# A change to a kernel

A Trainium2 kernel in raw Bass. Each change is traced through the code before it is run; then its result is given, and at the end why.

## The inputs

From the reference program:

~~~python
D_MODEL = 1024
BATCH = 1
SEQ = 256
DEPTH = 2
CTX_LEN = 256
GRID_W = 64
HEAD_DIM = 64
ROPE_THETA = 10000.0
EPS = 1e-6
NEG_INF = -1e30
D_FF = 2816
N_BRANCH = 4
BRANCH_W = 256
WA_Q_HEADS = 4
WA_KV_HEADS = 2
WA_WINDOW = 128
WA_BLOCK = 128
NA_HEADS = 4
NA_ROWS = 8
NA_COLS = 16
NA_QCOLS = 16
NA_KCOLS = 32
GA_Q_HEADS = 4
GA_KV_HEADS = 2
GA_BLOCK = 128
SSM_HEADS = 4
SSM_HEAD_DIM = 64
SSM_GROUPS = 2
SSM_STATE = 128
SSM_CONV = 5
SSM_CHUNK = 128
SSM_INNER = SSM_HEADS * SSM_HEAD_DIM
SSM_CONV_CH = SSM_INNER + 2 * SSM_GROUPS * SSM_STATE
IN_SIZES = (WA_Q_HEADS * HEAD_DIM, WA_KV_HEADS * HEAD_DIM, WA_KV_HEADS * HEAD_DIM,
            NA_HEADS * HEAD_DIM, NA_HEADS * HEAD_DIM, NA_HEADS * HEAD_DIM,
            GA_Q_HEADS * HEAD_DIM, GA_KV_HEADS * HEAD_DIM, GA_KV_HEADS * HEAD_DIM,
            SSM_INNER, SSM_CONV_CH, 2 * SSM_HEADS,
            N_BRANCH * D_MODEL)
kernel_name = 'hybrid_flow_backbone'
~~~

The reference program's inputs, by name, type and shape:

~~~text
x: float32 [1, 256, 1024]
c: float32 [1, 1024]
ctx: float32 [1, 256, 1024]
c_ctx: float32 [1024]
w_mod: float32 [2, 1024, 9216]
b_mod: float32 [2, 9216]
norm_ffn1: float32 [2, 1024]
ffn1_w_gate: float32 [2, 1024, 2816]
ffn1_w_up: float32 [2, 1024, 2816]
ffn1_w_down: float32 [2, 2816, 1024]
norm_mix: float32 [2, 1024]
w_in: float32 [2, 1024, 6920]
b_gate: float32 [2, 4096]
attn_sink: float32 [2, 4]
na_rpb: float32 [2, 4, 15, 31]
qk_norm_q: float32 [2, 64]
qk_norm_k: float32 [2, 64]
ssm_conv_w: float32 [2, 5, 768]
ssm_conv_b: float32 [2, 768]
ssm_dt_bias: float32 [2, 2, 4]
ssm_a_log: float32 [2, 2, 4]
ssm_d: float32 [2, 4]
ssm_norm: float32 [2, 256]
w_branch: float32 [2, 4, 256, 1024]
w_out: float32 [2, 1024, 1024]
norm_ffn2: float32 [2, 1024]
ffn2_w_gate: float32 [2, 1024, 2816]
ffn2_w_up: float32 [2, 1024, 2816]
ffn2_w_down: float32 [2, 2816, 1024]
final_norm: float32 [1024]
~~~

## The kernel

This version passes the check below. Parts that the changes do not touch are left out, as marked.

~~~python
from contextlib import ExitStack
import numpy as np
import concourse.bass as bass
from concourse import mybir
F32 = mybir.dt.float32
F32R = mybir.dt.float32r
ALU = mybir.AluOpType
ACT = mybir.ActivationFunctionType
AX_X = mybir.AxisListType.X
P = 128
LAYERS = 2
D = 1024
DC = D // P
LAT, CTX = 256, 256
TOK = LAT + CTX
FF = 2816
HD = 64
# ... lines 18 to 20 left out
SCALE = HD ** -0.5
# ... lines 22 to 26 left out
MOD_CHUNKS = 9 * DC
# ... lines 28 to 32 left out
V_BMOD, V_NORM, V_BGATE = 0, 72, 96
# ... lines 34 to 86 left out
class Signal:
    def __init__(self, nc, ctx, name, values, by=1):
        self.sem = ctx.enter_context(nc.semaphore(name))
        self.name, self.values, self.by, self.count = name, values, by, 0
    def done(self, ins, step=None):
        ins.then_inc(self.sem, self.by)
        self.count += self.by
        self.values[self.name, step] = self.count
    def mark(self, step):
        self.values[self.name, step] = self.count
    def wait(self, eng, step):
        eng.wait_ge(self.sem, self.values.get((self.name, step), self.by))
class Unit:
    def __init__(self, kind, rows, dmas):
        self.kind, self.rows, self.dmas = kind, rows, dmas
# ... lines 102 to 121 stand in the diff
        unit.slot = u % SLOTS
        count[unit.slot] += 16 * unit.dmas
        unit.loaded = count[unit.slot]
        unit.product = products
        products += unit.kind == "product"
    return units, first
def build(nc, values, x, c, ctx_tokens, c_ctx, w_mod, b_mod, norm_ffn1, ffn1_w_gate, ffn1_w_up, ffn1_w_down,
# ... lines 129 to 131 left out
    units, first = plan_units()
    product_units = [u for u, unit in enumerate(units) if unit.kind == "product"]
    ffn_weights = {1: (ffn1_w_gate, ffn1_w_up, ffn1_w_down), 2: (ffn2_w_gate, ffn2_w_up, ffn2_w_down)}
    with ExitStack() as ctx:
        def sb(name, shape, dt=F32, where=ctx):
            return where.enter_context(nc.sbuf_tensor(name, shape, dt))
        def signal(name, by=1):
            return Signal(nc, ctx, name, values, by)
        X = sb("X", [P, DC, TOK])
        h_hi = sb("h_hi", [P, DC, TOK], F32R)
        h_lo = sb("h_lo", [P, DC, TOK], F32R)
        raw = [sb(f"raw{s}", [P, SLOT_ROWS, P]) for s in range(SLOTS)]
        w_hi = [sb(f"w_hi{s}", [P, SLOT_ROWS, P], F32R) for s in range(2)]
        w_lo = [sb(f"w_lo{s}", [P, SLOT_ROWS, P], F32R) for s in range(2)]
        cst = sb("cst", [P, CONSTS])
        vec1 = sb("vec1", [P, LAYERS, P])
# ... lines 148 to 154 stand in the diff
        wa = sb("wa", [P, 2, TOK])
        wb = sb("wb", [P, 2, TOK])
# ... lines 157 to 163 left out
        gatev = sb("gatev", [P, 3, DC, 2])
# ... lines 165 to 171 left out
        tokb = sb("tokb", [P, 4, 8])
# ... lines 173 to 178 left out
        with ExitStack() as region:
            inner_hi = sb("inner_hi", [P, 8, TOK], F32R, region)
            inner_lo = sb("inner_lo", [P, 8, TOK], F32R, region)
        with ExitStack() as region:
# ... lines 183 to 188 left out
            with ExitStack() as merge:
                y_hi = sb("y_hi", [P, 8, TOK], F32R, merge)
                y_lo = sb("y_lo", [P, 8, TOK], F32R, merge)
        with ExitStack() as region:
            x_in = sb("x_in", [P, 4, D], F32, region)
            pack1 = sb("pack1", [P, LAYERS, P], F32, region)
# ... lines 195 to 200 stand in the diff
            return cst[:, lo:hi]
        def chunk(c):
            return Q[:, QCHUNKS.index(c)] if c in QCHUNKS else K[:, KCHUNKS.index(c)]
        loaded = [ctx.enter_context(nc.semaphore(f"loaded{s}")) for s in range(SLOTS)]
        unit_done = ctx.enter_context(nc.semaphore("unit_done"))
        hi_made = ctx.enter_context(nc.semaphore("hi_made"))
        lo_made = ctx.enter_context(nc.semaphore("lo_made"))
        silu_done = ctx.enter_context(nc.semaphore("silu_done"))
        inner_made = ctx.enter_context(nc.semaphore("inner_made"))
        inner_hi_made = ctx.enter_context(nc.semaphore("inner_hi_made"))
        inner_lo_made = ctx.enter_context(nc.semaphore("inner_lo_made"))
        added = ctx.enter_context(nc.semaphore("added"))
# ... lines 213 to 219 stand in the diff
        bias_loads = signal("bias_loads", 16)
        rows_written = signal("rows_written", 16)
# ... lines 222 to 224 left out
        cond_ready = signal("cond_ready")
        vectors = signal("vectors")
# ... lines 227 to 234 left out
        dve_chain = signal("dve_chain")
# ... lines 236 to 263 left out
        y_made = signal("y_made")
        cleared = signal("cleared")
# ... lines 266 to 272 left out
        scores_flat = scores[:, :, :].rearrange("p a b -> p (a b)")
# ... lines 274 to 298 left out
        add_first = {}
# ... lines 300 to 305 left out
        def _(sp):
            def columns(w, l, col, rows=None, row0=0):
                v = w[l].rearrange("(c p) n -> p c n", p=P)
# ... lines 309 to 335 stand in the diff
                    src = bass.AP(row.tensor, row.offset, [[2 * NA_COLS - 1, 2 * ROWS - 1], [0, GRID_W], [1, P]])
                    rows_written.done(sp.dma_start(bias_rows[l, h], src), "all")
            start_loads.done(sp.dma_start(pack1[0:MOD_CHUNKS, :, :], b_mod.rearrange("l (r c) -> r l c", c=P)))
            for n, w in enumerate((norm_ffn1, norm_mix, norm_ffn2)):
                r = V_NORM + n * DC
# ... lines 341 to 359 left out
            for l in range(LAYERS):
                if l > 0:
                    y_made.wait(sp, (l - 1, 7))
# ... lines 363 to 366 left out
                if l == 0:
                    rows_written.wait(sp, "all")
                for h in range(4):
                    for qr in range(ROWS):
                        t, a = qr // 2, qr % 2
                        src = bass.AP(bias_rows.tensor, bias_rows[l, h, ROWS - 1 - qr, 0, NA_COLS - 1:NA_COLS].offset,
# ... lines 373 to 390 stand in the diff
                            merge_unit(k, 0, 0)
                        with sp.Fori(1, DC) as d:
                            for k in range(4):
                                merge_unit(k, d, d)
# ... lines 395 to 442 stand in the diff
                        before(k)
                    hi, lo = rhs(k)
                    pe.matmul(psum, w_hi[s][:, row0 + k, :], hi, start=(k == 0), stop=False)
                    pe.matmul(psum, w_hi[s][:, row0 + k, :], lo, start=False, stop=False)
                    mm = pe.matmul(psum, w_lo[s][:, row0 + k, :], hi, start=False, stop=(k == rows - 1))
                if signal_it:
                    mm.then_inc(unit_done, 1)
            def h_rhs(n):
                return lambda k: (h_hi[:, k, 0:n], h_lo[:, k, 0:n])
            def sum_squares(key, n):
                for k in range(DC):
# ... lines 454 to 468 stand in the diff
                u0, a0 = first["down", l, ffn, part], add_first[l, (ffn, part)]
                rows = PARTS[part][1]
                last = inner_first[l, ffn, part] + rows
# ... lines 472 to 478 stand in the diff
            for l in range(LAYERS):
                pe.transpose(bank[0][:, l * P:(l + 1) * P], pack1[:, l, :], const("ident"))
            for l in range(LAYERS):
                mm = pe.transpose(bank[0][:, 256 + l * PACK2:256 + (l + 1) * PACK2], pack2[:, l, :], const("ident")[0:PACK2, 0:PACK2])
            pe_start.done(mm, "packs")
            for k in range(DC):
                if k >= 3:
                    start_copied.wait(pe, ("x", k - 3))
                for t in range(4):
                    mm = pe.transpose(bank[1 + k % 3][:, t * P:(t + 1) * P], x_in[:, t, k * P:(k + 1) * P], const("ident"))
# ... lines 489 to 519 stand in the diff
                    pe.matmul(bank[4][0:8, :], wdt_hi[:, k, :], h_hi[:, k, :], start=(k == 0), stop=False)
                    pe.matmul(bank[4][0:8, :], wdt_hi[:, k, :], h_lo[:, k, :], start=False, stop=False)
# ... lines 522 to 557 left out
                def mix(job):
                    br, h, st, _ = tasks[2 * job]
# ... lines 560 to 660 left out
                for g in range(2):
                    squares.wait(pe, (l, "ssm", g))
                    mm = pe.matmul(bank[6][:, 0:n], const("ones"), wa[:, g, 0:n], start=(g == 0), stop=(g == 1))
# ... lines 664 to 687 stand in the diff
                for part in range(len(PARTS)):
                    up(l, 2, part, n)
                    down(l, 2, part, n)
# ... lines 691 to 699 left out
        def _(act):
            def squares_of(key, n, source):
                for k in range(DC):
                    source(k)
                    if k >= 2:
                        sums.wait(act, (key, k - 2))
                    squares.done(act.activation(wa[:, k % 2, 0:n], X[:, k, 0:n], ACT.Square), (key, k))
            def root(key, psum_signal, step, psum, dst, scale):
                psum_signal.wait(act, step)
                roots.done(act.activation(dst, psum, ACT.Sqrt, bias=eps_col[0:psum.shape[0], 0:1], scale=scale), key)
            def norm_block(l, which, n, a_last, mod_i):
                def ready(k):
                    if a_last is None:
                        if k == 0:
                            start_copied.wait(act, ("x", DC - 1))
                    else:
# ... lines 716 to 722 stand in the diff
                        h_made.wait(act, (l, which, k - 2))
                    for st in streams(n):
                        cols = slice(st * LAT, (st + 1) * LAT)
                        ins = act.activation(wb[:, k % 2, cols], wa[:, k % 2, cols], ACT.Identity,
                                             bias=mod[:, 3 * mod_i * DC + k, st:st + 1],
                                             scale=gain[:, mod_i, k, st:st + 1])
                        modulated.done(ins, (l, which, k))
                    modulated.wait(act, (l, which, k))
                    h_hi_made.done(act.activation(h_hi[:, k, 0:n], wb[:, k % 2, 0:n], ACT.Copy), (l, which, k))
# ... lines 732 to 754 stand in the diff
            cleared.wait(act, "all")
            pe_start.wait(act, "packs")
            act_link(act, act.activation(vec1[:, :, :], bank[0][:, 0:2 * P].rearrange("p (l r) -> p l r", l=LAYERS), ACT.Copy))
# ... lines 758 to 763 stand in the diff
                pe_start.wait(act, ("x", k))
                start_copied.done(act.activation(X[:, k, :], bank[1 + k % 3][:, :], ACT.Copy), ("x", k))
# ... lines 766 to 771 stand in the diff
                for part in range(len(PARTS)):
                    up(l, 1, part, TOK)
                    plain_splits(first["down", l, 1, part], DC)
                norm_block(l, "mix", TOK, add_first[l, (1, 2)], 1)
# ... lines 776 to 778 left out
                for c in range(IN_CHUNKS):
                    n = tokens(l, "q") if c in QCHUNKS or c >= SC_ else TOK
                    act.wait_ge(unit_done, u0 + c + 1)
# ... lines 782 to 831 left out
                for t in range(n_tasks + 2):
                    if t < n_tasks:
# ... lines 834 to 842 left out
                        ins = act.activation(probs[:, s, 0:nk], src, ACT.Exp, bias=smax[:, s, 1:2], scale=SCALE, accum_out=smax[:, s, 2:3])
# ... lines 844 to 846 left out
                    if 1 <= t <= n_tasks:
                        s = t - 1
                        _, _, st, qt = tasks[s]
# ... lines 850 to 857 left out
                for h in range(4):
# ... lines 859 to 866 left out
                    for i, s in enumerate((2, 3, 0, 1)):
                        st, j = s // 2, s % 2
                        step = 4 * h + i
# ... lines 870 to 884 left out
                for b, c in enumerate(QCHUNKS):
                    ssm_out.wait(act, (l, 1))
                    y_stored.wait(act, (l, n_tasks // 2 - 1))
# ... lines 888 to 903 stand in the diff
                    if k == 0:
                        act.wait_ge(unit_done, first["out", l])
                    h_hi_made.done(act.activation(h_hi[:, k, 0:n], Q[:, k, 0:n], ACT.Copy), (l, "merged", k))
                plain_splits(first["out", l], DC)
# ... lines 908 to 913 left out
            squares_of(("final", 0), LAT, lambda k: act.wait_ge(added, a_last + k + 1))
            root("final", sums, (("final", 0), DC - 1), bank[6][:, 0:LAT], rstd[:, 0:LAT], 1.0 / D)
            for t in range(2):
                for half in range(2):
                    pe_start.wait(act, ("out", t, half))
                    ins = act.activation(out_rows[:, t, half * 512:(half + 1) * 512], bank[2 * t + half][:, :], ACT.Copy)
                    start_copied.done(ins, ("out", t))
        @block.vector
        def _(dve):
            def link(ins):
                dve_link(dve, ins)
            def split_h(key, n, source, k):
                h_hi_made.wait(dve, (*key, k))
                h_made.done(dve.tensor_tensor(h_lo[:, k, 0:n], source, h_hi[:, k, 0:n].bitcast(F32), ALU.subtract), (*key, k))
            def norm_block(l, which, n):
                key = (l, which)
                roots.wait(dve, key)
                link(dve.reciprocal(rstd[:, 0:n], rstd[:, 0:n]))
                for k in range(DC + 1):
                    if k < DC:
                        if k >= 2:
                            modulated.wait(dve, (l, which, k - 2))
                        normed.done(dve.tensor_tensor(wa[:, k % 2, 0:n], X[:, k, 0:n], rstd[:, 0:n], ALU.mult), (l, which, k))
                    if k >= 1:
                        split_h(key, n, wb[:, (k - 1) % 2, 0:n], k - 1)
# ... lines 939 to 957 stand in the diff
                            dve.tensor_tensor(inner_lo[:, at_chunk, 0:n], wb[:, b:b + 1, 0:n],
                                              inner_hi[:, at_chunk, 0:n].bitcast(F32), ALU.subtract).then_inc(inner_lo_made, 1)
                turns(dve, PARTS[part][1] // 2, body)
            def add_block(l, name, u0, n, gate_i):
                for d in range(DC):
                    dve.wait_ge(unit_done, u0 + d + 1)
                    for st in streams(n):
                        cols = slice(st * LAT, (st + 1) * LAT)
                        ins = dve.scalar_tensor_tensor(out=X[:, d, cols], in0=bank[4 + d % 2][:, cols], scalar=gatev[:, gate_i, d, st:st + 1],
# ... lines 967 to 972 stand in the diff
                    for half in range(2):
                        rows = slice(half * HD, (half + 1) * HD)
                        head = 4 * l + 2 * g + half
                        ins = dve.tensor_copy(skip_w[rows, l, g:g + 1], skip_all[rows, head:head + 1])
            link(ins)
            for l in range(LAYERS):
                last_layer = l == LAYERS - 1
                nq = tokens(l, "q")
# ... lines 981 to 1005 stand in the diff
                u0 = first["in", l]
                for c in range(IN_CHUNKS):
                    split_lo(dve, units[u0 + c].product + 2)
# ... lines 1009 to 1028 left out
                for i, c in enumerate((AQ, AQ + 1, AK, CQ, CQ + 1, CK)):
# ... lines 1030 to 1033 left out
                    ins = dve.tensor_tensor(rstd[:, 0:LAT], bank[6 + i % 2][:, 0:LAT], const("ropes"), ALU.mult)
# ... lines 1035 to 1037 left out
                    ins = dve.tensor_tensor(lat, lat, rstd[:, 0:LAT], ALU.add)
                    prepared.done(ins, (l, "rope", i))
                    prepared.wait(dve, (l, "rope", i))
                for i in range(2):
                    ins = dve.memset(padded[i][:, :, 0:2], 0.0)
                    ins = dve.memset(padded[i][:, :, 2 + LAT:4 + LAT], 0.0)
                pads_cleared.done(ins, l)
                for i in range(6):
# ... lines 1046 to 1051 left out
                    for j in range(CONV):
                        src = padded[i % 2][:, 0:ns, j:j + LAT]
                        w = vec2[:, l, V_CONVW + 6 * j + i:V_CONVW + 6 * j + i + 1]
                        if j == 0:
                            ins = dve.tensor_scalar(acc, src, w, None, ALU.mult)
# ... lines 1057 to 1120 left out
                def weigh(h, i):
# ... lines 1122 to 1124 left out
                    step = 4 * h + i
# ... lines 1126 to 1156 left out
                for g in range(2):
                    ssm_out.done(dve.scalar_tensor_tensor(out=chunk(Z + g)[:, 0:nq], in0=chunk(Z + g)[:, 0:nq], scalar=vec2[:, l, V_SNORM + g:V_SNORM + g + 1],
                                                          in1=rstd[:, 0:nq], op0=ALU.mult, op1=ALU.mult), (l, g))
                for b, c in enumerate(QCHUNKS):
                    y_hi_made.wait(dve, (l, b))
                    y_made.done(dve.tensor_tensor(y_lo[:, b, 0:nq], chunk(c)[:, 0:nq], y_hi[:, b, 0:nq].bitcast(F32), ALU.subtract), (l, b))
# ... lines 1163 to 1172 stand in the diff
                        work = wb[:, k % 2:k % 2 + 1, 0:nq]
                        branch = bank[4 + k][:, 0:nq].unsqueeze(1)
                        gate = wa[:, k % 2:k % 2 + 1, 0:nq]
# ... lines 1176 to 1182 stand in the diff
                                dve.wait_ge(branch_added, d * 3 + (3 * l * DC + k - 1))
                            dve.tensor_tensor(merged, merged, work, ALU.add).then_inc(branch_added, 1)
                turns(dve, DC, merge_turn)
# ... lines 1186 to 1194 left out
            link(dve.reciprocal(rstd[:, 0:LAT], rstd[:, 0:LAT]))
            for k in range(DC):
                normed.done(dve.scalar_tensor_tensor(out=X[:, k, 0:LAT], in0=X[:, k, 0:LAT], scalar=vec2[:, 0, V_FIN + k:V_FIN + k + 1],
                                                     in1=rstd[:, 0:LAT], op0=ALU.mult, op1=ALU.mult), ("final", k))
        @block.gpsimd
# ... lines 1200 to 1206 stand in the diff
        'ffn2_w_up', 'ffn2_w_down', 'final_norm']
_OUTS = [((1, LAT, D), 'float32')]
def kernel(**inputs):
# ... lines 1210 to 1216 left out
    for _ in range(2):
        nc = _bacc.Bacc("TRN2", target_bir_lowering=False, num_devices=1)
        args = [nc.dram_tensor(n, a.shape, _mybir.dt.from_np(a.dtype), kind="ExternalInput").ap() for n, a in arrays.items()]
        for i, (shape, dtype) in enumerate(_OUTS):
            args.append(nc.dram_tensor(f"out_{i}_dram", shape, _mybir.dt.from_np(_np.dtype(dtype)), kind="ExternalOutput").ap())
# ... lines 1222 to 1224 left out
~~~

## The check

Each version is built for the chip and then run in the instruction-level simulator with its race detector on. The run must end, and the outputs must be finite and agree with the reference within bounds. A version can fail by a data race, a semaphore race, a deadlock, NaN or inf, wrong values, a read of memory that it has not written, or a refusal by the build. The simulator fills memory that was never written with NaN and refuses most reads of bytes that still belong to an earlier tile.

## Change 1, to the kernel above

~~~diff
--- before.py
+++ after.py
@@ -102,20 +102,30 @@
 SLOTS = 4
 SLOT_ROWS = 10
 PARTS = [(0, 8), (8, 8), (16, 6)]
+MOD_FIRST = 28
+MOD_AT = {(0, 1, 0): (0, 28), (0, 1, 1): (0, 44), (0, 1, 2): (0, 60),
+          (0, 2, 0): (1, 0), (0, 2, 1): (1, 16), (0, 2, 2): (1, 32),
+          (1, 1, 0): (1, 44), (1, 1, 2): (1, 60)}
+MOD_EARLY = 3 * DC
 def plan_units():
     units, first = [], {}
     def stage(name, n, kind, rows, dmas=1):
         first[name] = len(units)
         units.extend(Unit(kind, rows, dmas) for _ in range(n))
     for l in range(LAYERS):
-        stage(("mod", l), MOD_CHUNKS, "mod", DC)
+        if l == 0:
+            stage("mod", MOD_FIRST, "mod", DC)
         for ffn in (1, 2):
             if ffn == 2:
                 stage(("in", l), IN_CHUNKS, "product", DC)
                 stage(("merge", l), 4 * DC, "product", DC + 2, 2)
                 stage(("out", l), DC, "product", DC)
             for part, (_, n) in enumerate(PARTS):
-                stage(("up", l, ffn, part), 2 * n, "product", DC)
+                first["up", l, ffn, part] = len(units)
+                for _ in range(2 * n):
+                    if (l, ffn, part) in MOD_AT:
+                        units.append(Unit("mod", DC, 1))
+                    units.append(Unit("product", DC, 1))
                 stage(("down", l, ffn, part), DC, "product", n)
     count, products = [0] * SLOTS, 0
     for u, unit in enumerate(units):
@@ -148,7 +158,8 @@
         vec2 = sb("vec2", [P, LAYERS, PACK2])
         skip_all = sb("skip_all", [P, LAYERS * 4])
         skip_w = sb("skip_w", [P, LAYERS, 2])
-        cact = sb("cact", [P, DC, 2])
+        cact = sb("cact", [P, DC, 32])
+        mod_row = sb("mod_row", [P, TOK])
         mod = sb("mod", [P, MOD_CHUNKS, 2])
         gain = sb("gain", [P, 3, DC, 2])
         rstd = sb("rstd", [P, TOK])
@@ -195,6 +206,7 @@
             pack2 = sb("pack2", [PACK2, LAYERS, P], F32, region)
             out_rows = sb("out_rows", [P, 2, D], F32, region)
         bias_rows = nc.dram_tensor("bias_rows", (LAYERS, 4, 2 * ROWS - 1, GRID_W, P), F32, kind="Internal").ap()
+        mod_rows = nc.dram_tensor("mod_rows", (LAYERS, 2, 4, MOD_CHUNKS * P), F32, kind="Internal").ap()
         bank = [ctx.enter_context(nc.psum_tensor(f"bank{b}", [P, TOK], F32)) for b in range(8)]
         def const(name):
             lo, hi = CONST_COLS[name]
@@ -213,7 +225,10 @@
         gate_done = ctx.enter_context(nc.semaphore("gate_done"))
         gated = ctx.enter_context(nc.semaphore("gated"))
         branch_added = ctx.enter_context(nc.semaphore("branch_added"))
-        mod_done = ctx.enter_context(nc.semaphore("mod_done"))
+        mod_copied = ctx.enter_context(nc.semaphore("mod_copied"))
+        mod_stored = ctx.enter_context(nc.semaphore("mod_stored"))
+        mod_loads = signal("mod_loads", 16)
+        mod_turned = signal("mod_turned")
         start_loads = signal("start_loads", 16)
         pack_loads = signal("pack_loads", 16)
         layer_loads = signal("layer_loads", 16)
@@ -309,27 +324,27 @@
                 if rows is not None:
                     v = v[:, row0:row0 + rows, :]
                 return v[:, :, bass.ds(col, P)]
-            def load(u, i, period, *sources):
+            def load(u, i, per, *sources):
                 unit = units[u]
                 if u >= SLOTS or not isinstance(i, int):
                     old = units[u - SLOTS] if isinstance(i, int) else unit
                     if old.kind == "mod":
-                        sp.wait_ge(unit_done, u - SLOTS + 1 + i * period)
+                        sp.wait_ge(unit_done, u - SLOTS + 1 + i * per[0])
                     else:
-                        n = units[u - SLOTS].product if isinstance(i, int) else unit.product - SLOTS
-                        sp.wait_ge(lo_made, n + 1 + i * period)
+                        n = old.product if isinstance(i, int) else unit.product - SLOTS * per[1] // per[0]
+                        sp.wait_ge(lo_made, n + 1 + i * per[1])
                 for rows, src in sources:
                     sp.dma_start(raw[unit.slot][:, rows[0]:rows[1], :], src).then_inc(loaded[unit.slot], 16)
             def stage(u0, n, source):
                 for j in range(SLOTS):
-                    load(u0 + j, 0, 0, *source(j))
+                    load(u0 + j, 0, (0, 0), *source(j))
                 turns = (n - SLOTS) // SLOTS
                 if turns > 0:
                     with sp.Fori(1, turns + 1) as i:
                         for j in range(SLOTS):
-                            load(u0 + j, i, SLOTS, *source(i * SLOTS + j))
+                            load(u0 + j, i, (SLOTS, SLOTS), *source(i * SLOTS + j))
                 for j in range(SLOTS * (turns + 1), n):
-                    load(u0 + j, 0, 0, *source(j))
+                    load(u0 + j, 0, (0, 0), *source(j))
             for l in range(LAYERS):
                 for h in range(4):
                     row = na_rpb[l, h, NA_ROWS - ROWS, 0:1]
@@ -373,18 +388,15 @@
                                       [[P - 1, GRID_W], [GRID_W * P, ROWS], [1, GRID_W]])
                         bias_loads.done(sp.dma_start(
                             nbias[a * GRID_W:(a + 1) * GRID_W, h, t, :].rearrange("p (r c) -> p r c", r=ROWS), src), l)
-                stage(first["mod", l], MOD_CHUNKS, lambda j: [((0, DC), columns(w_mod, l, j * P))])
+                if l == 0:
+                    stage(first["mod"], MOD_FIRST, lambda j: [((0, DC), columns(w_mod, 0, j * P))])
                 for ffn in (1, 2):
                     wg, wu, wd = ffn_weights[ffn]
                     if ffn == 2:
                         stage(first["in", l], IN_CHUNKS, lambda j: [((0, DC), columns(w_in, l, j * P))])
-                        def gate_source(j):
-                            if isinstance(j, int):
-                                d, k = j // 4, j % 4
-                            return d, k
                         u0 = first["merge", l]
                         def merge_unit(k, d, i):
-                            load(u0 + k, i, SLOTS,
+                            load(u0 + k, i, (SLOTS, SLOTS) if not isinstance(i, int) else (0, 0),
                                  ((0, DC), columns(w_in, l, GATE_COL + k * D + d * P)),
                                  ((DC, DC + 2), w_branch[l, k].rearrange("(c p) n -> p c n", p=P)[:, :, bass.ds(d * P, P)]))
                         for k in range(4):
@@ -395,48 +407,60 @@
                         stage(first["out", l], DC, lambda j: [((0, DC), columns(w_out, l, j * P))])
                     for part, (c0, n) in enumerate(PARTS):
                         u0 = first["up", l, ffn, part]
-                        def pair(i, j, chunk_col, turn):
-                            w = (wg, wu)[j % 2]
-                            load(u0 + j, turn, SLOTS, ((0, DC), columns(w, l, chunk_col)))
-                        for j in range(SLOTS):
-                            pair(0, j, (c0 + j // 2) * P, 0)
+                        extra = MOD_AT.get((l, ffn, part))
+                        step = 2 if extra else 1
+                        def turn_loads(i, per):
+                            for j in range(4):
+                                if extra:
+                                    load(u0 + 2 * j, i, per, ((0, DC), columns(w_mod, extra[0], i * (4 * P) + (extra[1] + j) * P)))
+                                load(u0 + step * j + step - 1, i, per,
+                                     ((0, DC), columns((wg, wu)[j % 2], l, i * (2 * P) + (c0 + j // 2) * P)))
+                        turn_loads(0, (0, 0))
                         with sp.Fori(1, n // 2) as i:
-                            for j in range(SLOTS):
-                                pair(i, j, (i * 2 + c0 + j // 2) * P, i)
+                            turn_loads(i, (4 * step, 4))
                         stage(first["down", l, ffn, part], DC, lambda j: [((0, n), columns(wd, l, j * P, n, c0))])
             for t in range(2):
                 start_copied.wait(sp, ("out", t))
                 out_stored.done(sp.dma_start(out[0, t * P:(t + 1) * P, :], out_rows[:, t, :]), t)
             out_stored.wait(sp, 1)
-        def split_hi(act, n, i=0, period=0):
+        def split_hi(act, n, i=0, per=(0, 0)):
             if n >= len(product_units):
                 return
             unit = units[product_units[n]]
-            act.wait_ge(loaded[unit.slot], unit.loaded + i * (16 * unit.dmas * period // SLOTS))
+            act.wait_ge(loaded[unit.slot], unit.loaded + i * (16 * unit.dmas * per[0] // SLOTS))
             if n >= 2:
-                act.wait_ge(unit_done, product_units[n - 2] + 1 + i * period)
+                act.wait_ge(unit_done, product_units[n - 2] + 1 + i * per[0])
             act.activation(w_hi[n % 2][:, 0:unit.rows, :], raw[unit.slot][:, 0:unit.rows, :], ACT.Copy).then_inc(hi_made, 1)
-        def split_lo(dve, n, i=0, period=0):
+        def split_lo(dve, n, i=0, per=(0, 0)):
             if n >= len(product_units):
                 return
             unit = units[product_units[n]]
-            dve.wait_ge(hi_made, n + 1 + i * period)
+            dve.wait_ge(hi_made, n + 1 + i * per[1])
             dve.tensor_tensor(w_lo[n % 2][:, 0:unit.rows, :], raw[unit.slot][:, 0:unit.rows, :],
                               w_hi[n % 2][:, 0:unit.rows, :].bitcast(F32), ALU.subtract).then_inc(lo_made, 1)
         def turns(eng, n_turns, body):
-            body(0, 0)
+            body(0)
             if n_turns > 2:
                 with eng.Fori(1, n_turns - 1) as i:
-                    body(i, i)
+                    body(i)
             if n_turns > 1:
-                body(n_turns - 1, n_turns - 1)
-        def at(u0, j, i):
-            return (u0 + 4 * i + j, 0, 0) if isinstance(i, int) else (u0 + j, i, SLOTS)
+                body(n_turns - 1)
+        def at(u0, j, i, step=1):
+            j = step * j + step - 1
+            return (u0 + 4 * step * i + j, 0, (0, 0)) if isinstance(i, int) else (u0 + j, i, (4 * step, 4))
+        def step_of(l, ffn, part):
+            return 2 if (l, ffn, part) in MOD_AT else 1
+        mod_first = {"start": 0}
+        n_mod = MOD_FIRST // 4
+        for key in sorted(MOD_AT):
+            mod_first[key] = n_mod
+            n_mod += PARTS[key[2]][1] // 2
+        mod_first["end"] = n_mod
         @block.tensor
         def _(pe):
-            def product(u, i, period, psum, rows, rhs, before=None, row0=0, signal_it=True):
+            def product(u, i, per, psum, rows, rhs, before=None, row0=0, signal_it=True):
                 unit = units[u]
-                pe.wait_ge(lo_made, unit.product + 1 + i * period)
+                pe.wait_ge(lo_made, unit.product + 1 + i * per[1])
                 s = unit.product % 2
                 for k in range(rows):
                     if before:
@@ -454,15 +478,40 @@
                     squares.wait(pe, (key, k))
                     mm = pe.matmul(bank[6][:, 0:n], const("ones"), wa[:, k % 2, 0:n], start=(k == 0), stop=(k == DC - 1))
                     sums.done(mm, (key, k))
+            def modulation(u, i, per, j, m):
+                unit = units[u]
+                pe.wait_ge(loaded[unit.slot], unit.loaded + i * (16 * per[0] // SLOTS))
+                if j == 0 and m is not None:
+                    pe.wait_ge(mod_copied, m)
+                for k in range(DC):
+                    rows = slice(32 * (k % 4), 32 * (k % 4) + 32)
+                    mm = pe.matmul(bank[7][rows, j * P:(j + 1) * P], cact[:, k, :], raw[unit.slot][:, k, :],
+                                   start=(k < 4), stop=(k >= 4))
+                mm.then_inc(unit_done, 1)
+            def turn_modulation(l, half):
+                mod_loads.wait(pe, (l, half))
+                r0, r1 = ((0, MOD_EARLY), (MOD_EARLY, MOD_CHUNKS))[half]
+                n = r1 - r0
+                pe.wait_ge(mod_copied, MOD_FIRST // 4 if (l, half) == (0, 0) else mod_first[{(0, 1): (0, 2, 0), (1, 0): (1, 1, 0), (1, 1): "end"}[l, half]])
+                for s in range(2):
+                    for j in range(4):
+                        mm = pe.matmul(bank[7][:, s * MOD_CHUNKS + r0:s * MOD_CHUNKS + r1], scores_flat[0:n, (4 * s + j) * P:(4 * s + j + 1) * P],
+                                       const("ident")[0:n, 0:n], start=(j == 0), stop=(j == 3))
+                mod_turned.done(mm, (l, half))
             def up(l, ffn, part, n):
                 u0, c0 = first["up", l, ffn, part], inner_first[l, ffn, part]
-                def body(i, _):
+                step = step_of(l, ffn, part)
+                def body(i):
                     for j in range(4):
+                        if step == 2:
+                            u, ii, per = at(u0, j, i, 2)
+                            m0 = mod_first[l, ffn, part]
+                            modulation(u - 1, ii, per, j, i + m0)
                         if not (isinstance(i, int) and i == 0):
                             read = silu_done if j % 2 == 0 else inner_made
                             pe.wait_ge(read, i * 2 + (c0 + j // 2 - 1))
                         wait_h = part == 0 and isinstance(i, int) and i == 0 and j == 0
-                        product(*at(u0, j, i), bank[j][:, 0:n], DC, h_rhs(n),
+                        product(*at(u0, j, i, step), bank[j][:, 0:n], DC, h_rhs(n),
                                 (lambda k: h_made.wait(pe, (l, ffn, k))) if wait_h else None)
                 turns(pe, PARTS[part][1] // 2, body)
             def down(l, ffn, part, n):
@@ -472,7 +521,7 @@
                 for d in range(DC):
                     if a0 + d >= 2:
                         pe.wait_ge(added, a0 + d - 1)
-                    product(u0 + d, 0, 0, bank[4 + d % 2][:, 0:n], rows, lambda k: (inner_hi[:, k, 0:n], inner_lo[:, k, 0:n]),
+                    product(u0 + d, 0, (0, 0), bank[4 + d % 2][:, 0:n], rows, lambda k: (inner_hi[:, k, 0:n], inner_lo[:, k, 0:n]),
                             (lambda k: pe.wait_ge(inner_lo_made, last - rows + k + 1)) if d == 0 else None)
             start_loads.wait(pe, "all")
             pack_loads.wait(pe, "all")
@@ -489,31 +538,27 @@
                 pe_start.done(mm, ("x", k))
             for l in range(LAYERS):
                 last_layer = l == LAYERS - 1
-                u0 = first["mod", l]
-                cond_ready.wait(pe, "c")
-                if l > 0:
-                    y_made.wait(pe, (l - 1, 7))
-                def mod_turn(i, _):
-                    for j in range(4):
-                        u, ii, period = at(u0, j, i)
-                        unit = units[u]
-                        pe.wait_ge(loaded[unit.slot], unit.loaded + ii * 16)
-                        for k in range(DC):
-                            mm = pe.matmul(bank[7][:, bass.ds(i * 8 + 2 * j, 2)], raw[unit.slot][:, k, :], cact[:, k, :],
-                                           start=(k == 0), stop=(k == DC - 1))
-                        mm.then_inc(unit_done, 1)
-                turns(pe, MOD_CHUNKS // 4, mod_turn)
+                if l == 0:
+                    cond_ready.wait(pe, "c")
+                    cleared.wait(pe, "all")
+                    def mod_turn(i):
+                        for j in range(4):
+                            u, ii, per = at(first["mod"], j, i)
+                            modulation(u, ii, (4, 4) if per[0] else per, j, None if isinstance(i, int) and i == 0 else i)
+                    turns(pe, MOD_FIRST // 4, mod_turn)
+                turn_modulation(l, 0)
                 sum_squares((l, 1), TOK)
                 for part in range(len(PARTS)):
                     up(l, 1, part, TOK)
                     down(l, 1, part, TOK)
+                turn_modulation(l, 1)
                 sum_squares((l, "mix"), TOK)
                 u0 = first["in", l]
                 for c in range(IN_CHUNKS):
                     if c >= 4:
                         projected.wait(pe, (l, c - 4))
                     n = tokens(l, "q") if c in QCHUNKS or c >= SC_ else TOK
-                    product(u0 + c, 0, 0, bank[c % 4][:, 0:n], DC, h_rhs(n),
+                    product(u0 + c, 0, (0, 0), bank[c % 4][:, 0:n], DC, h_rhs(n),
                             (lambda k: h_made.wait(pe, (l, "mix", k))) if c == 0 else None)
                 prepared.wait(pe, (l, "wdt"))
                 for k in range(DC):
@@ -664,24 +709,24 @@
                 prep_done.done(mm, (l, "ssm"))
                 u0 = first["merge", l]
                 g0 = l * 4 * DC
-                def merge_turn(d, _):
+                def merge_turn(d):
                     straight = isinstance(d, int)
                     for k in range(4):
                         if not (straight and d == 0):
                             pe.wait_ge(gated, d * 4 + (g0 + k - 3))
-                        u, ii, period = at(u0, k, d)
+                        u, ii, per = at(u0, k, d)
                         if straight and d == 0 and k == 0:
                             y_made.wait(pe, (l, 7))
-                        product(u, ii, period, bank[4 + k][:, 0:n], 2, lambda c: (y_hi[:, 2 * k + c, 0:n], y_lo[:, 2 * k + c, 0:n]),
+                        product(u, ii, per, bank[4 + k][:, 0:n], 2, lambda c: (y_hi[:, 2 * k + c, 0:n], y_lo[:, 2 * k + c, 0:n]),
                                 row0=DC, signal_it=False)
-                        product(u, ii, period, bank[k][:, 0:n], DC, h_rhs(n))
+                        product(u, ii, per, bank[k][:, 0:n], DC, h_rhs(n))
                 turns(pe, DC, merge_turn)
                 u0, a0 = first["out", l], add_first[l, "out"]
                 for d in range(DC):
                     pe.wait_ge(added, a0 + d - 1)
                     if d == 0:
                         pe.wait_ge(gated, g0 + 4 * DC)
-                    product(u0 + d, 0, 0, bank[4 + d % 2][:, 0:n], DC, h_rhs(n),
+                    product(u0 + d, 0, (0, 0), bank[4 + d % 2][:, 0:n], DC, h_rhs(n),
                             (lambda k: h_made.wait(pe, (l, "merged", k))) if d == 0 else None)
                 n = tokens(l, "ffn2")
                 sum_squares((l, 2), n)
@@ -716,7 +761,7 @@
                         act.wait_ge(added, a_last + k + 1)
                 squares_of((l, which), n, ready)
                 root((l, which), sums, ((l, which), DC - 1), bank[6][:, 0:n], rstd[:, 0:n], 1.0 / D)
-                vectors.wait(act, l)
+                vectors.wait(act, (l, min(mod_i, 1)))
                 for k in range(DC):
                     normed.wait(act, (l, which, k))
                     if k >= 2:
@@ -732,23 +777,30 @@
             def up(l, ffn, part, n):
                 u0, c0 = first["up", l, ffn, part], inner_first[l, ffn, part]
                 n0 = units[u0].product
-                def body(i, _):
+                step = step_of(l, ffn, part)
+                def body(i):
                     straight = isinstance(i, int)
                     for j in range(4):
-                        _, ii, period = at(u0, j, i)
+                        _, ii, per = at(u0, j, i, step)
                         c = c0 + j // 2
                         if j % 2 == 0:
-                            act.wait_ge(unit_done, u0 + j + 1 + i * 4)
+                            act.wait_ge(unit_done, u0 + step * (j + 1) + i * (4 * step))
                             if not (straight and c + 2 * i < 2):
                                 act.wait_ge(inner_made, i * 2 + (c - 1))
                             act.activation(wa[:, (j // 2) % 2, 0:n], bank[j][:, 0:n], ACT.Silu).then_inc(silu_done, 1)
-                        s = n0 + j + 2 + (4 * i if straight else 0)
-                        split_hi(act, s, ii, period)
+                        split_hi(act, n0 + j + 2 + (4 * i if straight else 0), ii, per)
                         if j % 2 == 1:
                             act.wait_ge(inner_made, i * 2 + (c + 1))
                             act.activation(inner_hi[:, bass.ds(i * 2 + j // 2, 1), 0:n], wb[:, (j // 2) % 2:(j // 2) % 2 + 1, 0:n],
                                            ACT.Copy).then_inc(inner_hi_made, 1)
+                    if step == 2:
+                        copy_modulation(u0 + 7 + i * 8, i + mod_first[l, ffn, part])
                 turns(act, PARTS[part][1] // 2, body)
+            def copy_modulation(done, m):
+                act.wait_ge(unit_done, done)
+                if not (isinstance(m, int) and m == 0):
+                    act.wait_ge(mod_stored, m * 32)
+                act.activation(mod_row[:, :], bank[7][:, :], ACT.Copy).then_inc(mod_copied, 1)
             def plain_splits(u0, count):
                 for j in range(count):
                     split_hi(act, units[u0].product + j + 2)
@@ -758,6 +810,7 @@
             start_copied.done(act.activation(vec2[:, :, :], bank[0][:, 256:256 + 2 * PACK2].rearrange("p (l r) -> p l r", l=LAYERS),
                                              ACT.Copy), "packs")
             start_copied.wait(act, "packs")
+            cleared.wait(act, "all")
             act_link(act, act.activation(cact[:, :, 0], vec2[:, 0, V_C:V_C + DC], ACT.Silu))
             cond_ready.done(act.activation(cact[:, :, 1], vec2[:, 0, V_CC:V_CC + DC], ACT.Silu), "c")
             for k in range(DC):
@@ -766,6 +819,7 @@
             for l in range(LAYERS):
                 last_layer = l == LAYERS - 1
                 if l == 0:
+                    turns(act, MOD_FIRST // 4, lambda i: copy_modulation(first["mod"] + 4 + i * 4, i))
                     for s in range(2):
                         split_hi(act, s)
                 norm_block(l, 1, TOK, None if l == 0 else add_first[l - 1, (2, 2)], 0)
@@ -888,16 +942,16 @@
                     y_hi_made.done(act.activation(y_hi[:, b, 0:n], chunk(c)[:, 0:n], ACT.Copy), (l, b))
                 u0 = first["merge", l]
                 n0, g0 = units[u0].product, l * 4 * DC
-                def merge_turn(d, _):
+                def merge_turn(d):
                     straight = isinstance(d, int)
                     for k in range(4):
-                        _, ii, period = at(u0, k, d)
+                        _, ii, per = at(u0, k, d)
                         act.wait_ge(unit_done, u0 + k + 1 + d * 4)
                         if not (straight and d == 0 and k < 2):
                             act.wait_ge(gated, d * 4 + (g0 + k - 1))
                         act.activation(wa[:, k % 2, 0:n], bank[k][:, 0:n], ACT.Sigmoid,
                                        bias=vec1[:, l, bass.ds(d + (V_BGATE + k * DC), 1)]).then_inc(gate_done, 1)
-                        split_hi(act, n0 + k + 2 + (4 * d if straight else 0), ii, period)
+                        split_hi(act, n0 + k + 2 + (4 * d if straight else 0), ii, per)
                 turns(act, DC, merge_turn)
                 for k in range(DC):
                     act.wait_ge(branch_added, 3 * (l * DC + k + 1))
@@ -939,19 +993,20 @@
             def up(l, ffn, part, n):
                 u0, c0 = first["up", l, ffn, part], inner_first[l, ffn, part]
                 n0 = units[u0].product
-                def body(i, _):
+                step = step_of(l, ffn, part)
+                def body(i):
                     straight = isinstance(i, int)
                     for j in range(4):
-                        _, ii, period = at(u0, j, i)
+                        _, ii, per = at(u0, j, i, step)
                         c = c0 + j // 2
                         b = (j // 2) % 2
                         if j % 2 == 1:
-                            dve.wait_ge(unit_done, u0 + j + 1 + i * 4)
+                            dve.wait_ge(unit_done, u0 + step * (j + 1) + i * (4 * step))
                             dve.wait_ge(silu_done, i * 2 + (c + 1))
                             if not (straight and c + 2 * i < 2):
                                 dve.wait_ge(inner_lo_made, i * 2 + (c - 1))
                             dve.tensor_tensor(wb[:, b, 0:n], bank[j][:, 0:n], wa[:, b, 0:n], ALU.mult).then_inc(inner_made, 1)
-                        split_lo(dve, n0 + j + 2 + (4 * i if straight else 0), ii, period)
+                        split_lo(dve, n0 + j + 2 + (4 * i if straight else 0), ii, per)
                         if j % 2 == 1:
                             dve.wait_ge(inner_hi_made, i * 2 + (c + 1))
                             at_chunk = bass.ds(i * 2 + j // 2, 1)
@@ -967,6 +1022,23 @@
                                                        in1=X[:, d, cols], op0=ALU.mult, op1=ALU.add)
                     ins.then_inc(added, 1)
                     split_lo(dve, units[u0 + d].product + 2)
+            def modulation_vectors(l, half):
+                start_copied.wait(dve, "packs")
+                mod_turned.wait(dve, (l, half))
+                if l > 0 and half == 0:
+                    dve.wait_ge(added, add_first[l - 1, (2, 2)] + DC)
+                r0, r1 = ((0, MOD_EARLY), (MOD_EARLY, MOD_CHUNKS))[half]
+                for s in range(2):
+                    link(dve.tensor_tensor(mod[:, r0:r1, s], bank[7][:, s * MOD_CHUNKS + r0:s * MOD_CHUNKS + r1],
+                                           vec1[:, l, V_BMOD + r0:V_BMOD + r1], ALU.add))
+                for i in ((0,), (1, 2))[half]:
+                    for s in range(2):
+                        link(dve.scalar_tensor_tensor(out=gain[:, i, :, s], in0=mod[:, (3 * i + 1) * DC:(3 * i + 2) * DC, s], scalar=1.0,
+                                                      in1=vec1[:, l, V_NORM + i * DC:V_NORM + (i + 1) * DC], op0=ALU.add, op1=ALU.mult))
+                    ins = dve.tensor_scalar(gatev[:, i, :, :], mod[:, (3 * i + 2) * DC:(3 * i + 3) * DC, :],
+                                            1.0 if i == 1 else 0.5, None, ALU.mult)
+                vectors.done(ins, (l, half))
+                vectors.wait(dve, (l, half))
             start_loads.wait(dve, "all")
             for l in range(LAYERS):
                 for g in range(2):
@@ -981,25 +1053,12 @@
                 if l == 0:
                     for s in range(2):
                         split_lo(dve, s)
-                start_copied.wait(dve, "packs")
-                dve.wait_ge(unit_done, first["mod", l] + MOD_CHUNKS)
-                if l > 0:
-                    dve.wait_ge(added, add_first[l - 1, (2, 2)] + DC)
-                sums_by_chunk = bank[7][:, 0:2 * MOD_CHUNKS].rearrange("p (c s) -> p c s", s=2)
-                link(dve.tensor_tensor(mod[:, :, 0], sums_by_chunk[:, :, 0], vec1[:, l, V_BMOD:V_BMOD + MOD_CHUNKS], ALU.add))
-                link(dve.tensor_tensor(mod[:, :, 1], sums_by_chunk[:, :, 1], vec1[:, l, V_BMOD:V_BMOD + MOD_CHUNKS], ALU.add))
-                for i in range(3):
-                    for s in range(2):
-                        link(dve.scalar_tensor_tensor(out=gain[:, i, :, s], in0=mod[:, (3 * i + 1) * DC:(3 * i + 2) * DC, s], scalar=1.0,
-                                                      in1=vec1[:, l, V_NORM + i * DC:V_NORM + (i + 1) * DC], op0=ALU.add, op1=ALU.mult))
-                    ins = dve.tensor_scalar(gatev[:, i, :, :], mod[:, (3 * i + 2) * DC:(3 * i + 3) * DC, :],
-                                            1.0 if i == 1 else 0.5, None, ALU.mult)
-                vectors.done(ins, l)
-                vectors.wait(dve, l)
+                modulation_vectors(l, 0)
                 norm_block(l, 1, TOK)
                 for part in range(len(PARTS)):
                     up(l, 1, part, TOK)
                     add_block(l, (1, part), first["down", l, 1, part], TOK, 0)
+                modulation_vectors(l, 1)
                 norm_block(l, "mix", TOK)
                 act_prepared.wait(dve, (l, "wdt_hi"))
                 prepared.done(dve.tensor_tensor(wdt_lo[:, :, :], wdt_raw[:, :, :], wdt_hi[:, :, :].bitcast(F32), ALU.subtract), (l, "wdt"))
@@ -1163,10 +1222,10 @@
                 y_made.wait(dve, (l, 7))
                 u0 = first["merge", l]
                 n0, g0 = units[u0].product, l * 4 * DC
-                def merge_turn(d, _):
+                def merge_turn(d):
                     straight = isinstance(d, int)
                     for k in range(4):
-                        _, ii, period = at(u0, k, d)
+                        _, ii, per = at(u0, k, d)
                         dve.wait_ge(unit_done, u0 + k + 1 + d * 4)
                         dve.wait_ge(gate_done, d * 4 + (g0 + k + 1))
                         merged = Q[:, bass.ds(d, 1), 0:nq]
@@ -1176,7 +1235,7 @@
                         if k == 1 and not (straight and d == 0):
                             dve.wait_ge(branch_added, d * 3 + 3 * l * DC)
                         dve.tensor_tensor(merged if k == 0 else work, gate, branch, ALU.mult).then_inc(gated, 1)
-                        split_lo(dve, n0 + k + 2 + (4 * d if straight else 0), ii, period)
+                        split_lo(dve, n0 + k + 2 + (4 * d if straight else 0), ii, per)
                         if k > 0:
                             dve.wait_ge(gated, d * 4 + (g0 + k + 1))
                             if k > 1:
@@ -1200,7 +1259,34 @@
         def _(pool):
             pool.memset(eps_col[:, :], EPS)
             pool.memset(tokf[:, :, :], 0.0)
-            cleared.done(pool.memset(tokb[:, :, :], 0.0), "all")
+            pool.memset(tokb[:, :, :], 0.0)
+            cleared.done(pool.memset(cact[:, :, :], 0.0), "all")
+            def store_modulation(l, chunk0, m):
+                pool.wait_ge(mod_copied, m + 1)
+                for s in range(2):
+                    pool.dma_start(mod_rows[l, s, :, bass.ds(chunk0 * P, 4 * P)], mod_row[s::32, :]).then_inc(mod_stored, 16)
+            def load_modulation(l, half, m):
+                pool.wait_ge(mod_stored, 32 * m)
+                r0, r1 = ((0, MOD_EARLY), (MOD_EARLY, MOD_CHUNKS))[half]
+                if half == 1:
+                    mod_turned.wait(pool, (l, 0))
+                elif l > 0:
+                    y_made.wait(pool, (l - 1, 7))
+                mod_loads.done(pool.dma_start(scores_flat[0:r1 - r0, :].rearrange("r (q c) -> r q c", c=P),
+                                              mod_rows[l].rearrange("s j (r c) -> r (s j) c", c=P)[r0:r1]), (l, half))
+            with pool.Fori(0, MOD_FIRST // 4) as i:
+                store_modulation(0, i * 4, i)
+            load_modulation(0, 0, MOD_FIRST // 4)
+            for key in sorted(MOD_AT):
+                l, chunk0 = MOD_AT[key]
+                if key == (0, 2, 0):
+                    load_modulation(0, 1, mod_first[key])
+                if key == (1, 1, 0):
+                    load_modulation(1, 0, mod_first[key])
+                m0 = mod_first[key]
+                with pool.Fori(0, PARTS[key[2]][1] // 2) as i:
+                    store_modulation(l, i * 4 + chunk0, i + m0)
+            load_modulation(1, 1, mod_first["end"])
 _INS = ['x', 'c', 'ctx', 'c_ctx', 'w_mod', 'b_mod', 'norm_ffn1', 'ffn1_w_gate', 'ffn1_w_up', 'ffn1_w_down',
         'norm_mix', 'w_in', 'b_gate', 'attn_sink', 'na_rpb', 'qk_norm_q', 'qk_norm_k', 'ssm_conv_w', 'ssm_conv_b',
         'ssm_dt_bias', 'ssm_a_log', 'ssm_d', 'ssm_norm', 'w_branch', 'w_out', 'norm_ffn2', 'ffn2_w_gate',
~~~

### Trace

1. The hunks in diff order.
- Plan: 28 "mod" units at the start. The others alternate with products in the `up` stages named in `MOD_AT`.
- Buffers: `cact` becomes [P, 8, 32]; `mod_row` [P, 512] and DRAM `mod_rows` are new.
- Semaphores: `mod_done` goes. `mod_copied`, `mod_stored`, `mod_loads`, `mod_turned` come.
- SP: `load` takes a pair `per`; `turn_loads` replaces `pair`. `split_hi`, `split_lo`, `at` and `turns` follow.
- PE: `modulation` and `turn_modulation` on `bank[7]`; the old `mod_turn` with its `y_made` wait goes.
- ACT: `copy_modulation` from `bank[7]` to `mod_row`; `vectors` is keyed by half.
- DVE: `modulation_vectors(l, half)` reads `bank[7]`.
- Pool: clears `cact`, stores `mod_row`, loads `scores_flat`.

2. Are all chunks covered? Layer 0: 0–27 at the start, then 28–43, 44–59, 60–71 (16, 16, 12 units). Layer 1: 0–15, 16–31, 32–43, then 44–59 and 60–71. Both reach 72. `mod_first` counts turns of four: 7, 11, 15, then (0,2,0)=18, 22, 26, (1,1,0)=29, (1,1,2)=33, "end"=36. The waits before each `turn_modulation`, 7, 18, 29 and 36, each cover the chunks of that half.

3. Are slot waits right with a step of 2? For a mod at u0+4 in turn i, the old unit is u0+8i, and `unit_done >= u-SLOTS+1+8i` is that unit. For a product, `unit.product - 4*4//8` is two products back, which is unit u-4. Each slot takes two loads per turn, and `16*8//4` = 32 per turn agrees. With step 1 the old values return. The last turn is an integer, so `n0 + j + 2 + 4*i` indexes real units into the down stage. A mod unit's `.product` is the number of the next product, so `n0` is right.

4. Can the look-ahead deadlock? ACT at j=1 splits product n0+3, unit u0+7. SP first loads u0+6, which needs unit_done u0+3, the mod that PE runs before product j=1 without waiting for anything ACT does later. At j=3 unit u0+11 needs u0+10, whose old unit u0+6 is a mod PE has finished before product j=3, for which ACT waits through `inner_made`. In turn i+1 PE waits for `mod_copied`, which ACT raises at the end of turn i after those waits. No cycle shows.

5. Operands of `modulation`: `cact[:, k, :]` is [128, 32], `raw` is [128, 128], and the output is 32 partitions at 0, 32, 64 or 96, by 128 columns. k=0..3 start four quadrants and k=4..7 add once to each. The start for j=1 clears bits over the whole bank and quadrant, yet j=0 is complete by then and its data stay, as the Trainium skill's PSUM page says. Every row and all 512 columns are written, so the ACT copy reads no stale word. Columns 2–31 of `cact` are zeroed by Pool, and `cleared` is awaited before ACT fills columns 0 and 1.

6. Stores and reloads. `mod_row[s::32, :]` is four rows of 512, matching `mod_rows[l, s, :, 512 columns]`. ACT's m-th copy waits `mod_stored >= 32*m`, and at that time just 2m stores have been issued, so the shared count is exact. The reload puts 24 or 48 rows of eight 128-column pieces in `scores_flat`; PE multiplies with the identity and sums the four j pieces per stream. The definition and placement of `scores` are left out, so its aliasing with `inner_hi` is not judged.

7. Who orders `bank[7]` in the starting stage? Copy m waits `unit_done` 4+4i, and the next turn's j=0 waits `mod_copied >= m`. `turn_modulation(0, 0)` waits for 7 copies. These close.

8. Who orders the DVE reads of `bank[7]` in `modulation_vectors(0, 0)`? They wait `mod_turned`, then read columns 0:24 and 72:96 of all partitions. The next PE writer of the bank should wait for them. PE runs `turn_modulation(l, 0)`, `sum_squares((l, 1), TOK)`, then `up(0, 1, 0)`. There, at i=0, j=0, `modulation(u - 1, ...)` comes before `product`, and the h_made wait sits in the product only. The first mod, u=28, waits `loaded[0]` and `mod_copied >= 7`, and its k=0 matmul writes rows 0:32, columns 0:128 of `bank[7]`.

9. Does any of PE's waits carry a DVE event that follows the reads?
- `loaded` for unit 28 comes from SP, which waited on `unit_done` of mod 24.
- `mod_copied >= 7` is ACT's seventh copy, made before `turn_modulation` even wrote.
- `squares` come from ACT: `squares_of` waits `start_copied` and `sums`; ACT's `vectors.wait` comes after `root`, after the last square. ACT's `split_hi(0)` and `split_hi(1)` wait only loads.
- PE's `lo_made` wait is in the product after the mod, and DVE ran those splits before `modulation_vectors` anyway.

So nothing orders DVE's two reads before PE's write. In time ACT's eight squares likely give DVE room, but that is no semaphore order. The bytes overlap: columns 0:24 and 72:96 lie within 0:128, and it is the same bank and quadrant. A real overlap would also be a bank collision by the PSUM page.

10. Is it also open in layer 1? `turn_modulation(1, 0)` is followed by squares that wait `added`, which DVE raises before its reads, then `up(1, 1, 0)` whose mod at m=29 waits `mod_copied >= 29`, already met. It is the same gap.

11. Half 1: after `turn_modulation(l, 1)` the printed PE path goes to the `in` products, whose `h_made` wait (l, "mix") follows DVE's reads through `vectors` and `modulated`. Closed. The mods of (0,2,0) come after PE's wait for `gated` at `g0 + 4 * DC` before the `out` products, so late DVE users of the bank in the printed lines are behind. `gain` and `mod` rewrites for layer 1 wait `added` of the last ffn2.

12. Weighing: slots, counts, chunk cover and operands hold up, and values should be right in simulated time. The unordered pair is PE's first interleaved modulation write against DVE's read of `bank[7]` in `modulation_vectors(l, 0)`. It is first met in layer 0 and is open on every schedule, since no wait joins the two. The forecast is a data race reported by the detector.

Verdict before the run: it fails with a data race (chance of passing: 13 in 100).

### Result

The version failed with a data race.

~~~text
PsumBankConflict: PSUM bank conflict (core 0): PE WRITE(bank7) and the earlier DVE READ(bank7) both use PSUM bank 7, partitions 0-31, and nothing orders them: the earlier instruction is DVE instruction #12 and engine PE is only synchronized with DVE instructions through #0.
Prior Instruction I-16340 : DVE TensorTensor wait:S[dve_chain]>=2 out=[dt.float32@mod_set+1:[[144, 128], [2, 24]]] in=[dt.float32@bank7_set+72:[[512, 128], [1, 24]], dt.float32@vec1_set:[[256, 128], [1, 24]]] op=AluOpType.add  update:S[dve_chain]++1
Current Instruction I-1836 :  PE Matmult wait:S[mod_copied]>=7 out=[dt.float32@bank7_set:[[512, 32], [1, 128]]] in=[dt.float32@raw0_set:[[1280, 128], [1, 128]], dt.float32@cact_set:[[256, 128], [1, 32]]] start_tensor_calc=True stop_tensor_calc=False tile_size=(128, 32) tile_position=(0, 0) 
~~~

## Trying a fix

Steps 8 to 10 found this. The message's PE Matmult, with `mod_copied` at 7, is unit 28's first write of `bank7` columns 0:128; DVE #12 is the read at +72, while PE knows DVE only through #0. PE needs `vectors` (l, 0), in both layers.

~~~diff
--- before.py
+++ after.py
@@ -549,4 +549,5 @@
                 turn_modulation(l, 0)
                 sum_squares((l, 1), TOK)
+                vectors.wait(pe, (l, 0))
                 for part in range(len(PARTS)):
                     up(l, 1, part, TOK)
~~~

DVE raises `vectors` after both bank reads have been joined through `link`, so the wait orders each layer's first interleaved modulation write. DVE needs only `mod_turned` and work PE has already issued, so no cycle shows; units 29 and 31 load after mods 25 and 27. The next `vectors` increment follows on DVE. The remaining risk is a fault hidden so far, chiefly the placement of `scores`, which is not printed and is loaded while layer 0's first feed-forward may still run. Chance of passing: 75 in 100.

The patched version passed the check.

The run confirms that the wait on `vectors` closes the reported race, and no such race is reported in layer 1; the patched version was not run on a chip. The patch cures the fault, giving up overlap between the first modulation and DVE's gain and gate work; a signal after the second bias add would be tighter. "DVE needs only `mod_turned` and work PE has already issued" is false: it also waits for ACT's `start_copied`, and in layer 0 its splits before that wait for ACT's `hi_made`; neither needs PE to be past the new wait, so the conclusion of no cycle holds. The `scores` risk guessed at left-out lines. The body of `dve_link`, which `link` calls, is left out too; the message's wait and increment on `dve_chain` show the chain that the try relied on.

## Why change 1 failed

The Trainium skill's PSUM page gives the rule: accesses by two engines to one bank and quadrant must be ordered. In the older kernel DVE also read `bank[7]` for its bias adds, but PE went on to `sum_squares` on `bank[6]` and then to a product that waits `h_made`, which follows the reads.

An overlap on the chip would give a collision error and wrong reads; a late read would take `mod` from overwritten sums.

The trace in hindsight. The forecast was right. Step 8 decided it by finding a bank write ahead of any `h_made` wait, and step 9 by going through PE's waits on `loaded`, `mod_copied`, `squares` and `lo_made`.

Step 10's same gap in layer 1 was not run as a fault of its own; the patched version closes it too, its wait being keyed by `l`. The turn counts of step 2 recount. Step 6 left the aliasing of `scores` open, on left-out lines, and the pass shows no fault from it in the simulator. Step 9's remark that eight squares "likely give DVE room" was a guess about time. Step 4 credits the wait for product j=3 to `inner_made`; in the code the split at j=3 comes before that wait and is held by `split_hi`'s own `unit_done` wait on the same product, so its conclusion is unchanged.

To carry over. When an access to PSUM is moved ahead of a wait, check that some wait before it still follows every other engine's earlier accesses to the same bank and quadrant; a wait that comes after the access is too late.
